# A change to a kernel

A Trainium2 kernel in raw Bass. Each change is traced through the code before it is run; then its result is given, and at the end why.

## The inputs

From the reference program:

~~~python
D_MODEL = 1024
BATCH = 1
SEQ = 1024
DEPTH = 2
GRID_W = 64
CTX_LEN = 256
EPS = 1e-6
NEG_INF = -1e30
HEAD_DIM = 64
N_Q_HEADS = (D_MODEL // 2) // HEAD_DIM
N_KV_HEADS = N_Q_HEADS // 4
Q_GROUP = N_Q_HEADS // N_KV_HEADS
WINDOW = 128
BLOCK = 128
ROPE_BASE = 10000.0
ATT_WIDTH = N_Q_HEADS * HEAD_DIM
KV_WIDTH = N_KV_HEADS * HEAD_DIM
GM_WIDTH = D_MODEL // 2
GM_GROUPS = 8
GM_GROUP_DIM = GM_WIDTH // GM_GROUPS
CHUNK = 128
Q_END = ATT_WIDTH
KV_END = Q_END + 2 * KV_WIDTH
IN_WIDTH = KV_END + 2 * GM_WIDTH
MIX_WIDTH = ATT_WIDTH + GM_WIDTH
POOL_SIZES = (2, 4, 8, 16)
POOL_GROUPS = len(POOL_SIZES)
POOL_GROUP_DIM = D_MODEL // POOL_GROUPS
D_FF_DENSE = 256 * ((8 * D_MODEL // 3 + 255) // 256)
N_EXPERTS = 8
TOP_K = 2
D_FF_EXPERT = 7 * D_MODEL // 2
N_EVEN = (DEPTH + 1) // 2
N_ODD = DEPTH // 2
kernel_name = "hybrid_window_gmlp_pool_moe_dit"
_drawn_inputs = setup_inputs
def setup_inputs(seed: int = 0) -> dict:
    key = jax.random.key(seed)
    ks = jax.random.split(key, 24)
    D = D_MODEL
    f32 = jnp.float32
    nrm = lambda k, shp, s: jax.random.normal(k, shp, f32) * s
    return {
        "x": nrm(ks[0], (BATCH, SEQ, D), 1.0),
        "c": nrm(ks[1], (BATCH, D), 1.0),
        "ctx": nrm(ks[2], (BATCH, CTX_LEN, D), 1.0),
        "c_ctx": nrm(ks[3], (D,), 1.0),
        "w_ada": nrm(ks[4], (DEPTH, D, 6 * D), D ** -0.5),
        "b_ada": nrm(ks[5], (DEPTH, 6 * D), 0.02),
        "w_in": nrm(ks[6], (N_EVEN, D, IN_WIDTH), D ** -0.5),
        "attn_sink": nrm(ks[7], (N_EVEN, N_Q_HEADS), 1.0),
        "gm_gain": 1.0 + nrm(ks[8], (N_EVEN, GM_WIDTH), 0.1),
        "gm_w_s": nrm(ks[9], (N_EVEN, GM_GROUPS, CHUNK, CHUNK), CHUNK ** -0.5),
        "gm_b_s": 1.0 + nrm(ks[10], (N_EVEN, GM_GROUPS, CHUNK), 0.1),
        "w_out": nrm(ks[11], (N_EVEN, MIX_WIDTH, D), MIX_WIDTH ** -0.5),
        "ffn_w_gate": nrm(ks[12], (N_EVEN, D, D_FF_DENSE), D ** -0.5),
        "ffn_w_up": nrm(ks[13], (N_EVEN, D, D_FF_DENSE), D ** -0.5),
        "ffn_w_down": nrm(ks[14], (N_EVEN, D_FF_DENSE, D), D_FF_DENSE ** -0.5),
        "pool_w": nrm(ks[15], (N_ODD, POOL_GROUPS, POOL_GROUP_DIM, POOL_GROUP_DIM), POOL_GROUP_DIM ** -0.5),
        "pool_scale": 1.0 + nrm(ks[16], (N_ODD, D), 0.1),
        "router_w": nrm(ks[17], (N_ODD, D, N_EXPERTS), D ** -0.5),
        "moe_w_gate": nrm(ks[18], (N_ODD, N_EXPERTS, D, D_FF_EXPERT), D ** -0.5),
        "moe_w_up": nrm(ks[19], (N_ODD, N_EXPERTS, D, D_FF_EXPERT), D ** -0.5),
        "moe_w_down": nrm(ks[20], (N_ODD, N_EXPERTS, D_FF_EXPERT, D), D_FF_EXPERT ** -0.5),
        "final_gain": 1.0 + nrm(ks[21], (D,), 0.1),
    }
def setup_inputs(seed=0):
    import zlib
    import numpy as np
    out = dict(_drawn_inputs(seed))
    spreads = {}
    factors = {'attn_sink': 31.127}
    for name, (base, spread) in spreads.items():
        noise = np.random.default_rng([zlib.crc32(name.encode()), seed]).standard_normal(out[name].shape)
        drawn = base * np.exp(spread * noise) if base else spread * noise
        out[name] = __import__('jax').numpy.asarray(drawn.astype(out[name].dtype))
    for name, factor in factors.items():
        out[name] = (out[name] * factor).astype(out[name].dtype)
    return out
~~~

## The kernel

This version passes the check below. Parts that the changes do not touch are left out, as marked.

~~~python
from contextlib import ExitStack
import numpy as np
import concourse.bass as bass
from concourse import mybir
P = 128
D = 1024
SEQ = 1024
CTX_LEN = 256
DEPTH = 2
GRID_W = 64
EPS = 1e-6
NEG_INF = -1e30
HEAD = 64
# ... lines 14 to 17 left out
GM_GROUPS = 8
# ... lines 19 to 24 left out
TOP_K = 2
REST_VECTORS = [(0, v) for v in range(2, 6)] + [(1, v) for v in range(6)]
KD = D // P
TX = SEQ // P
TC = CTX_LEN // P
CHUNK_FF = 256
FB = CHUNK_FF // P
TOKENS = 512
TILES_PASS = TOKENS // P
ROUND = 16
WIDTHS = (128, 144, 160) + tuple(range(256, TOKENS + 1, ROUND))
MAX_PASSES = N_EXPERTS + (TOP_K * SEQ - N_EXPERTS) // TOKENS
MAX_PASSES_PAD = 16
SLOT_TILES = MAX_PASSES * TILES_PASS
LISTED_TILES = SLOT_TILES + TILES_PASS
def constants():
    f = np.float32
    out = {"ident": np.eye(P, dtype=f), "ones": np.ones((P, P), f)}
    axis = HEAD // 2
# ... lines 44 to 57 left out
    tile = [slice(i * P, (i + 1) * P) for i in range(TX)]
    out["band"] = np.stack([full[:, tile[i], tile[i]] for i in (0, 1, TX - 1)], 1)
# ... lines 60 to 65 stand in the diff
    return {name: np.ascontiguousarray(a) for name, a in out.items()}
def phase_semaphores(nc, ctx, phase):
# ... lines 68 to 71 left out
    def sem(name):
        used.append(nc.alloc_semaphore(f"{phase}_{name}"))
        return used[-1]
    ctx.callback(clear)
    return sem
def modulation_phase(nc, mod, dram, keep):
    F, R = mybir.dt.float32, mybir.dt.float32r
    ACT, ALU = mybir.ActivationFunctionType, mybir.AluOpType
    ctx = ExitStack()
    with ctx:
        def sb(n, s, d=F):
            return ctx.enter_context(nc.sbuf_tensor(f"mod_{n}", s, d))
        def ps(n, s):
            bank = ctx.enter_context(nc.psum_tensor(f"mod_{n}_ps", [P, 512], F))
# ... lines 86 to 88 left out
        sem = phase_semaphores(nc, ctx, "mod")
        WBUF = 2
# ... lines 91 to 97 left out
        square = sb("square", [P, D])
        sums = sb("sums", [P, TX + TC])
        mean = sb("mean", [P, TX + TC])
        root = sb("root", [P, TX + TC])
        rstd = sb("rstd", [P, TX + TC])
# ... lines 103 to 105 left out
        turn_ps = [ps(f"turn{i}", [P, TOKENS]) for i in range(3)]
        small_ld, x_ld = sem("small_ld"), [sem(f"x_ld{i}") for i in range(3)]
        w_ld = [sem(f"w_ld{i}") for i in range(WBUF)]
        silu, lhs, wide_mm, wide_out, col_mm, col_out = (
            sem(n) for n in ("silu", "lhs", "wide_mm", "wide_out", "col_mm", "col_out"))
        squared, rooted, dchain, normed = sem("squared"), sem("rooted"), sem("dchain"), sem("normed")
        turned, whole, rounded, split = sem("turned"), sem("whole"), sem("rounded"), sem("split")
        CHUNKS = 2 * D // 512
        GROUPS = [(0, 4, 0), (4, 4, 0), (TX, TC, 2)]
        block = ctx.enter_context(nc.Block())
        @block.sync
        def _(sp):
            sp.dma_start(c_col[:, 0, :], mod["c"].rearrange("a (k p) -> p (a k)", p=P)).then_inc(small_ld, 16)
            sp.dma_start(c_col[:, 1, :], mod["c_ctx"].rearrange("(k p) -> p k", p=P)).then_inc(small_ld, 16)
            sp.dma_start(keep["ident"][:, :], dram["ident"]).then_inc(small_ld, 16)
            for n in range(CHUNKS):
                if n >= WBUF:
                    sp.wait_ge(wide_out, n - WBUF + 1)
                s = slice(n * 512, (n + 1) * 512)
                sp.dma_start(w_sb[n % WBUF][:, :, :], mod["w_ada"][0, :, s].rearrange("(k p) f -> p k f", p=P))\
                  .then_inc(w_ld[n % WBUF], 16)
                sp.dma_start(b_sb[n % WBUF][:, :], mod["b_ada"][0, s].partition_broadcast(P)).then_inc(w_ld[n % WBUF], 16)
        @block.gpsimd
        def _(pool):
            x_tiles = mod["x"].rearrange("a (t p) d -> p (a t) d", p=P)
            pool.dma_start(x_sb[:, 0:4, :], x_tiles[:, 0:4, :]).then_inc(x_ld[0], 16)
            pool.dma_start(x_sb[:, 4:TX, :], x_tiles[:, 4:TX, :]).then_inc(x_ld[1], 16)
            pool.dma_start(x_sb[:, TX:TX + TC, :], mod["ctx"].rearrange("a (t p) d -> p (a t) d", p=P)).then_inc(x_ld[2], 16)
# ... lines 134 to 173 left out
        def _(act):
# ... lines 175 to 188 left out
            for first, tiles, col in GROUPS:
                w = tiles * P
                for k in range(KD):
# ... lines 192 to 194 left out
                    act.activation(x_full[:, i % 2, 0:w], turn_ps[i % 3][:, 0:w], ACT.Identity,
                                   scale=keep["attn_cols"][:, col, k:k + 1], bias=keep["attn_cols"][:, col + 1, k:k + 1])\
# ... lines 197 to 238 left out
def projection_phase(nc, w_in, dram, keep):
    F, R = mybir.dt.float32, mybir.dt.float32r
    ACT, ALU = mybir.ActivationFunctionType, mybir.AluOpType
    ctx = ExitStack()
    with ctx:
        def sb(n, s, d=F):
            return ctx.enter_context(nc.sbuf_tensor(f"proj_{n}", s, d))
        def ps(n, s):
            bank = ctx.enter_context(nc.psum_tensor(f"proj_{n}_ps", [P, 512], F))
# ... lines 248 to 250 left out
        sem = phase_semaphores(nc, ctx, "proj")
# ... lines 252 to 262 left out
        square = sb("square", [P, W])
        out_ps = [ps(f"out{i}", [P, W]) for i in range(4)]
        turn_ps = [ps(f"turn{i}", [P, 4, P]) for i in range(2)]
        tab_ld, raw_ld = sem("tab_ld"), [sem(f"raw_ld{i}") for i in range(2)]
        rounded, split, mm, turned, turned_out, ready, chain, squared = (
            sem(n) for n in ("rounded", "split", "mm", "turned", "turned_out", "ready", "chain", "squared"))
# ... lines 269 to 275 left out
        block = ctx.enter_context(nc.Block())
# ... lines 277 to 358 left out
            def link(ins):
                chain_n[0] += 1
                ins.then_inc(chain, 1)
                dve.wait_ge(chain, chain_n[0])
# ... lines 363 to 416 left out
        def _(pool):
            pool.wait_ge(turned_out, len(turns))
def attention_phase(nc, sink, w_ada, dram, keep):
    F, R = mybir.dt.float32, mybir.dt.float32r
    ACT, ALU, AX = mybir.ActivationFunctionType, mybir.AluOpType, mybir.AxisListType
    ctx = ExitStack()
    with ctx:
        def sb(n, s, d=F):
            return ctx.enter_context(nc.sbuf_tensor(f"att_{n}", s, d))
        def ps(n, s):
            return ctx.enter_context(nc.psum_tensor(f"att_{n}_ps", s, F))
        sem = phase_semaphores(nc, ctx, "att")
# ... lines 429 to 435 left out
        zeros = sb("zeros", [P, D // 2])
        zeroed, cleared = sem("zeroed"), sem("cleared")
# ... lines 438 to 440 left out
        sink_exp, sums, total, inverse = ([sb(f"{n}{i}", [P, 1]) for i in range(3)] for n in ("sink_exp", "sums", "total", "inverse"))
# ... lines 442 to 446 left out
        turn_ps = ps("turn", [P, 1024])
        out_ps = [ps(f"out{i}", [P, 512]) for i in range(2)]
        ld, made, scored, chain, minus_ok, exp_ok = (sem(n) for n in ("ld", "made", "scored", "chain", "minus", "exp"))
        turned, copied, valued, scaled, inverse_ok, written = (
            sem(n) for n in ("turned", "copied", "valued", "scaled", "inverse_ok", "written"))
# ... lines 452 to 455 left out
        block = ctx.enter_context(nc.Block())
# ... lines 457 to 477 left out
        def _(pool):
            pool.memset(zeros[:, :], 0.0).then_inc(zeroed, 1)
# ... lines 480 to 535 left out
            def link(ins):
                chain_n[0] += 1
                ins.then_inc(chain, 1)
                dve.wait_ge(chain, chain_n[0])
# ... lines 540 to 620 left out
def modulation_rest_phase(nc, b_ada, w_out, dram, keep):
    F = mybir.dt.float32
    ACT, ALU = mybir.ActivationFunctionType, mybir.AluOpType
    ctx = ExitStack()
    with ctx:
        def sb(n, s):
            return ctx.enter_context(nc.sbuf_tensor(f"rest_{n}", s, F))
        sem = phase_semaphores(nc, ctx, "rest")
# ... lines 629 to 636 left out
        ld, row_mm, row_out, col_mm, biased, stored = (
            sem(n) for n in ("ld", "row_mm", "row_out", "col_mm", "biased", "stored"))
# ... lines 639 to 642 left out
        block = ctx.enter_context(nc.Block())
# ... lines 644 to 676 left out
        def _(act):
            for b in range(BLOCKS):
                act.wait_ge(raw_ld[b % 2], 16 * (b // 2 + 1))
                act.activation(keep["w_out_hi"][:, b * KB:(b + 1) * KB, :], raw[b % 2][:, :, :], ACT.Copy).then_inc(rounded, 1)
        @block.vector
        def _(dve):
# ... lines 683 to 695 left out
            for at, i in enumerate(columns):
                layer, vec = REST_VECTORS[i]
                cols = keep["ffn_cols"] if layer == 0 else keep["moe_cols"]
                slot, added = {3: (1, 0.0), 4: (0, 1.0), 5: (2, 0.0)}[vec]
                dve.scalar_tensor_tensor(cols[:, slot, :], col_ps[:, at, :], added, col_bias[:, at, :], ALU.add, ALU.add)
def mixer_output_phase(nc, gm, dram, keep):
    F, R = mybir.dt.float32, mybir.dt.float32r
    ACT, ALU = mybir.ActivationFunctionType, mybir.AluOpType
    ctx = ExitStack()
    with ctx:
        def sb(n, s, d=F):
            return ctx.enter_context(nc.sbuf_tensor(f"mix_{n}", s, d))
        def ps(n, s):
            bank = ctx.enter_context(nc.psum_tensor(f"mix_{n}_ps", [P, 512], F))
# ... lines 710 to 712 left out
        sem = phase_semaphores(nc, ctx, "mix")
# ... lines 714 to 716 left out
        bias = sb("bias", [P, GM_GROUPS])
        gain = sb("gain", [P, GM])
        mean, root, rstd = sb("mean", [P, TX]), sb("root", [P, TX]), sb("rstd", [P, TX])
# ... lines 720 to 726 left out
        x_norm = [sb(f"x_norm{i}", [P, D]) for i in range(2)]
        square = sb("square", [P, D])
        ssum, smean, sroot, srstd = (sb(n, [P, TX]) for n in ("ssum", "smean", "sroot", "srstd"))
        gm_ps = [ps(f"gm{i}", [P, TX, HEAD]) for i in range(2)]
        turn_ps = [ps(f"turn{i}", [P, 4, P]) for i in range(2)]
        y_ps = [ps(f"y{i}", [P, 512]) for i in range(4)]
        ld, x_ld = sem("ld"), [sem(f"x_ld{i}") for i in range(2)]
        w_turned, w_copied, chain, rooted, v_ok, mixed, gm_ok = (
            sem(n) for n in ("w_turned", "w_copied", "chain", "rooted", "v_ok", "mixed", "gm_ok"))
        turned, cat_rounded, cat_split, y_mm, y_read, x_ok, squared, s_mean, s_root, s_rstd, x_normed = (
            sem(n) for n in ("turned", "cat_rounded", "cat_split", "y_mm", "y_read", "x_ok", "squared", "s_mean", "s_root",
                             "s_rstd", "x_normed"))
        x_st = [sem(f"x_st{i}") for i in range(2)]
        mean_ok = sem("mean_ok")
# ... lines 741 to 743 left out
        block = ctx.enter_context(nc.Block())
        x_tiles = gm["x"].rearrange("a (t p) d -> (a t) p d", p=P)
        @block.sync
        def _(sp):
            sp.dma_start(w_s[:, :, :], gm["w_s"].rearrange("a g t s -> t (a g) s")).then_inc(ld, 16)
            sp.dma_start(bias[:, :], gm["b_s"].rearrange("a g t -> t (a g)")).then_inc(ld, 16)
            sp.dma_start(gain[:, :], gm["gain"][0, :].partition_broadcast(P)).then_inc(ld, 16)
            for t in range(TX):
                if t >= 2:
                    sp.wait_ge(x_ok, t - 1)
                sp.dma_start(x_in[t % 2][:, :], x_tiles[t]).then_inc(x_ld[t % 2], 16)
        @block.gpsimd
        def _(pool):
            for t in range(TX):
                pool.wait_ge(x_normed, t + 1)
                pool.dma_start(dram["x1"][t * P:(t + 1) * P, :], x_new[t % 2][:, :]).then_inc(x_st[t % 2], 16)
                pool.dma_start(dram["xn"][t * P:(t + 1) * P, :], x_norm[t % 2][:, :]).then_inc(x_st[t % 2], 16)
            for i in range(2):
                pool.wait_ge(x_st[i], 32 * (TX // 2))
# ... lines 763 to 802 left out
        def _(act):
# ... lines 804 to 816 left out
            def norm(t):
                act.wait_ge(x_ok, t + 1)
                if t:
                    act.wait_ge(squared, t)
                act.activation(square[:, :], x_new[t % 2][:, :], ACT.Square, accum_out=ssum[:, t:t + 1]).then_inc(squared, 1)
                act.wait_ge(s_mean, t + 1)
                act.activation(sroot[:, t:t + 1], smean[:, t:t + 1], ACT.Sqrt).then_inc(s_root, 1)
                act.wait_ge(s_rstd, t + 1)
                if t >= 2:
                    act.wait_ge(x_st[t % 2], 32 * (t // 2))
                act.activation(x_norm[t % 2][:, :], x_new[t % 2][:, :], ACT.Copy, scale=srstd[:, t:t + 1]).then_inc(x_normed, 1)
# ... lines 828 to 833 left out
        def _(dve):
            chain_n = [0]
            def link(ins):
                chain_n[0] += 1
                ins.then_inc(chain, 1)
                dve.wait_ge(chain, chain_n[0])
# ... lines 840 to 858 left out
            def add(t):
                dve.wait_ge(y_mm, t + 1)
                if t:
                    dve.wait_ge(x_ok, t)
# ... lines 863 to 865 left out
                x.then_inc(y_read, 1)
                dve.wait_ge(y_read, t + 1)
                dve.wait_ge(x_ld[t % 2], 16 * (t // 2 + 1))
                if t >= 2:
                    dve.wait_ge(x_st[t % 2], 32 * (t // 2))
                    dve.wait_ge(x_normed, t - 1)
                dve.tensor_tensor(x_new[t % 2][:, :], gated[:, :], x_in[t % 2][:, :], ALU.add).then_inc(x_ok, 1)
            def norm(t):
                dve.wait_ge(squared, t + 1)
                dve.tensor_scalar(smean[:, t:t + 1], ssum[:, t:t + 1], 1.0 / D, EPS, ALU.mult, ALU.add).then_inc(s_mean, 1)
                dve.wait_ge(s_root, t + 1)
                dve.reciprocal(srstd[:, t:t + 1], sroot[:, t:t + 1]).then_inc(s_rstd, 1)
# ... lines 878 to 882 left out
            for t in range(TX):
                if t + 1 < TX:
# ... lines 885 to 891 stand in the diff
    with ctx:
        def sb(n, s, d=F):
            return ctx.enter_context(nc.sbuf_tensor(f"pool_{n}", s, d))
        def ps(n, s):
            bank = ctx.enter_context(nc.psum_tensor(f"pool_{n}_ps", [P, 512], F))
# ... lines 897 to 899 left out
        sem = phase_semaphores(nc, ctx, "pool")
        G = len(POOL_SIZES)
        GD = D // G
        band = sb("band", [P, G, 3, P])
        edge = sb("edge", [P, G, 2, P])
        weights = sb("weights", [P, G, GD // P, GD])
        shift, scale, gate, scales = (sb(n, [P, D]) for n in ("shift", "scale", "gate", "scales"))
        y_in = sb("y_in", [P, TX, D])
# ... lines 908 to 928 stand in the diff
            for t in range(TX):
                sp.dma_start(x[:, t, :], dram["x1"][t * P:(t + 1) * P, :]).then_inc(y_ld[t], 16)
                sp.dma_start(y_in[:, t, :], dram["y_dense"][t * P:(t + 1) * P, :]).then_inc(y_ld[t], 16)
                if t == 0:
                    for i, to in enumerate((shift, scale)):
                        sp.dma_start(to[:, :], dram["pool_mod"][i, :].partition_broadcast(P)).then_inc(mod_ld, 16)
# ... lines 935 to 941 stand in the diff
        def _(pool):
            for t in range(TX):
                pool.wait_ge(y_ld[t], 32)
# ... lines 945 to 954 stand in the diff
                pe.wait_ge(h_ok, min(t + 2, TX))
                if t:
                    pe.wait_ge(copied, 2 * t)
                which = 0 if t == 0 else 2 if t == TX - 1 else 1
                for g in range(G):
# ... lines 960 to 965 left out
                    if g % 2:
                        m.then_inc(diffed, 1)
            def turn(t):
                for half in range(2):
                    pe.wait_ge(copied, 2 * t + half + 1)
                    if t:
                        pe.wait_ge(turned_out, 2 * t + half - 1)
                    for j in range(4):
                        k = 4 * half + j
                        m = pe.transpose(turn_ps[half][:, j, :], diff[t % 2][:, k * P:(k + 1) * P], ident[:, :])
# ... lines 976 to 981 stand in the diff
                    bank = y_ps[2 * (t % 2) + g * GD // 512]
                    at = g * GD % 512
                    for c in range(GD // P):
# ... lines 985 to 991 stand in the diff
                    difference(t + 1)
                turn(t)
                if t:
                    project(t - 1)
# ... lines 996 to 1007 stand in the diff
                    if t >= 2:
                        act.wait_ge(turned, 2 * (t - 1))
                    act.activation(diff[t % 2][:, half * 512:(half + 1) * 512], diff_ps[half][:, :], ACT.Copy)\
                       .then_inc(copied, 1)
            def copy_turned(t):
                for half in range(2):
                    act.wait_ge(turned, 2 * t + half + 1)
                    if t >= 2:
                        act.wait_ge(y_mm, t - 1)
                    act.activation(diff_t[t % 2][:, 4 * half:4 * half + 4, :], turn_ps[half][:, :, :], ACT.Copy)\
# ... lines 1018 to 1033 stand in the diff
                if t:
                    norm(t - 1)
            norm(TX - 1)
        @block.vector
        def _(dve):
            chain_n = [0]
            def link(ins):
# ... lines 1041 to 1064 stand in the diff
                for half in range(2):
                    cols = slice(half * 512, (half + 1) * 512)
                    m = dve.tensor_tensor(gated[:, cols], y_ps[2 * (t % 2) + half][:, :], scales[:, cols], ALU.mult)
                m.then_inc(y_read, 1)
# ... lines 1069 to 1075 stand in the diff
    ctx = ExitStack()
    with ctx:
        def sb(n, s, d=F):
            return ctx.enter_context(nc.sbuf_tensor(f"route_{n}", s, d))
        def ps(n, s):
            bank = ctx.enter_context(nc.psum_tensor(f"route_{n}_ps", [P, 512], F))
# ... lines 1082 to 1084 left out
        sem = phase_semaphores(nc, ctx, "route")
        E = N_EXPERTS
        router = sb("router", [P, KD, E])
        before = sb("before", [P, P])
        ones = sb("ones", [P, P])
# ... lines 1090 to 1096 stand in the diff
        best_at = sb("best_at", [P, TX, E], mybir.dt.uint32)
        best_f = sb("best_f", [P, TX, E])
        chosen = [sb(f"chosen{i}", [P, TX, E]) for i in range(TOP_K)]
# ... lines 1100 to 1108 left out
        slot_f = sb("slot_f", [P, TOP_K, TX])
# ... lines 1110 to 1112 left out
        M = MAX_PASSES_PAD
        started, ended, here, part, counts = (sb(n, [P, M, E]) for n in ("started", "ended", "here", "part", "counts"))
# ... lines 1115 to 1162 stand in the diff
                        pe.wait_ge(h_ok, i - 2)
                    for t in range(4):
                        m = pe.transpose(turn_ps[i % 3][:, t * P:(t + 1) * P], x[:, 4 * g + t, k * P:(k + 1) * P],
                                         keep["ident"][:, :])
                    m.then_inc(turned, 1)
                    if i >= 1:
                        logits_of(i - 1)
            logits_of(2 * KD - 1)
            for t in range(TX):
# ... lines 1172 to 1181 stand in the diff
                k = i % KD
                act.wait_ge(turned, i + 1)
                act.activation(h[i][:, :], turn_ps[i % 3][:, :], ACT.Identity, scale=keep["moe_cols"][:, 0, k:k + 1],
                               bias=keep["moe_cols"][:, 1, k:k + 1]).then_inc(h_ok, 1)
            act.wait_ge(gap_ok, 1)
            act.activation(gap_exp[:, :], gap[:, :], ACT.Exp).then_inc(exp_ok, 1)
        @block.vector
        def _(dve):
            chain_n = [0]
            def link(ins):
                chain_n[0] += 1
                ins.then_inc(chain, 1)
                dve.wait_ge(chain, chain_n[0])
            def over_tiles(ap):
                return ap.unsqueeze(1).to_broadcast([P, TX, E])
            for g in range(2):
# ... lines 1198 to 1204 stand in the diff
            link(m)
            for t in range(TX):
# ... lines 1207 to 1213 left out
            dve.tensor_tensor(either[:, :, :], chosen[0][:, :, :], chosen[1][:, :, :], ALU.add).then_inc(either_ok, 1)
            dve.tensor_tensor(gap[:, :], best[:, :, 1], best[:, :, 0], ALU.subtract).then_inc(gap_ok, 1)
            dve.wait_ge(exp_ok, 1)
# ... lines 1217 to 1219 left out
            dve.wait_ge(ranked, 1)
# ... lines 1221 to 1243 left out
            link(dve.scalar_tensor_tensor(slots[:, :, :], over_tiles(starts[:, :]), float(TOKENS), ranks[:, :, :],
                                          ALU.mult, ALU.add))
            for i in range(TOP_K):
# ... lines 1247 to 1252 stand in the diff
            dve.tensor_tensor(started[:, :, :], by_pass, by_expert(starts[:, :]), ALU.is_ge)
            dve.tensor_tensor(ended[:, :, :], by_pass, by_expert(ends[:, :]), ALU.is_lt)
            link(dve.tensor_tensor(part[:, :, :], by_expert(starts[:, :]), by_pass, ALU.subtract))
# ... lines 1256 to 1262 left out
            dve.reduce_sum(table_f[:, 0, :], part[:, :, :], AX.X)
            link(dve.tensor_tensor(above[:, :, :], count[:, :].unsqueeze(2).to_broadcast([P, M, len(WIDTHS)]),
                                   width_of[:, :].unsqueeze(1).to_broadcast([P, M, len(WIDTHS)]), ALU.is_gt))
# ... lines 1266 to 1271 stand in the diff
    ctx = ExitStack()
    with ctx:
        def sb(n, s, d=F):
            return ctx.enter_context(nc.sbuf_tensor(f"out_{n}", s, d))
        sem = phase_semaphores(nc, ctx, "out")
# ... lines 1277 to 1279 left out
        square = sb("square", [P, D])
        result = [sb(f"result{i}", [P, D]) for i in range(2)]
        sums, mean, root, rstd = (sb(n, [P, TX]) for n in ("sums", "mean", "root", "rstd"))
        ld, x_ok, squared, mean_ok, rooted, ready, done, chain = (
            sem(n) for n in ("ld", "x_ok", "squared", "mean_ok", "rooted", "ready", "done", "chain"))
        x_ld = [sem(f"x_ld{t}") for t in range(TX)]
        y_ld = [sem(f"y_ld{t}") for t in range(TX)]
        stored = [sem(f"stored{i}") for i in range(2)]
        block = ctx.enter_context(nc.Block())
        @block.sync
        def _(sp):
            sp.dma_start(gain[:, :], final_gain.partition_broadcast(P)).then_inc(ld, 16)
            for t in range(TX):
                sp.dma_start(x[:, t, :], dram["x3"][t * P:(t + 1) * P, :]).then_inc(x_ld[t], 16)
            rows = out.rearrange("a (t p) d -> (a t) p d", p=P)
            for t in range(TX):
                sp.wait_ge(done, t + 1)
                sp.dma_start(rows[t], result[t % 2][:, :]).then_inc(stored[t % 2], 16)
            for i in range(2):
                sp.wait_ge(stored[i], 16 * (TX // 2))
        @block.gpsimd
        def _(pool):
            for t in range(TX):
                for i in range(TOP_K):
                    pool.indirect_dma_start(y[:, t, i, :], None, dram["y"],
                                            bass.IndirectOffsetOnAxis(ap=keep["slot"][:, i, t:t + 1], axis=0)).then_inc(y_ld[t], 16)
        @block.scalar
        def _(act):
            for t in range(TX):
                act.wait_ge(x_ok, t + 1)
                if t:
                    act.wait_ge(squared, t)
                act.activation(square[:, :], x[:, t, :], ACT.Square, accum_out=sums[:, t:t + 1]).then_inc(squared, 1)
                act.wait_ge(mean_ok, t + 1)
                act.activation(root[:, t:t + 1], mean[:, t:t + 1], ACT.Sqrt).then_inc(rooted, 1)
        @block.vector
        def _(dve):
# ... lines 1317 to 1324 left out
            def norm(t):
                dve.wait_ge(squared, t + 1)
                dve.tensor_scalar(mean[:, t:t + 1], sums[:, t:t + 1], 1.0 / D, EPS, ALU.mult, ALU.add).then_inc(mean_ok, 1)
                dve.wait_ge(rooted, t + 1)
                dve.reciprocal(rstd[:, t:t + 1], root[:, t:t + 1]).then_inc(ready, 1)
                dve.wait_ge(ready, t + 1)
                if t >= 2:
                    dve.wait_ge(stored[t % 2], 16 * (t // 2))
                dve.scalar_tensor_tensor(result[t % 2][:, :], x[:, t, :], rstd[:, t:t + 1], gain[:, :], ALU.mult, ALU.mult)\
                   .then_inc(done, 1)
# ... lines 1335 to 1340 left out
def expert_mlp_phase(nc, name, shape, weights, columns, ident, rows_of, y_rows, table, prepare=None, gate_row=None):
    F, R = mybir.dt.float32, mybir.dt.float32r
    ACT, ALU, AX = mybir.ActivationFunctionType, mybir.AluOpType, mybir.AxisListType
# ... lines 1344 to 1347 left out
        def sb(n, s, d=F):
            return ctx.enter_context(nc.sbuf_tensor(f"{name}_{n}", s, d))
# ... lines 1350 to 1354 left out
        sem = phase_semaphores(nc, ctx, name)
# ... lines 1356 to 1374 left out
        x_loaded, all_stored = (sem(n) for n in ("x_ld", "all_st"))
# ... lines 1376 to 1381 left out
        y_done, y_added, y_turned, y_left, y_right = (sem(n) for n in ("y_mm", "y_add", "y_t2", "y_l", "y_r"))
# ... lines 1383 to 1387 left out
        block = ctx.enter_context(nc.Block())
# ... lines 1389 to 1921 left out
            each_width(dve, "dve", one_pass)
def backbone(nc, a, tables, out):
# ... lines 1924 to 1930 stand in the diff
        outer.enter_context(nc.allow_non_contiguous_dma(reason="small vectors and tables, one number to a partition"))
        def sb(stack, n, s, d=F):
            return stack.enter_context(nc.sbuf_tensor(n, s, d))
        keep = {
            "ident": sb(outer, "ident", [P, P]),
# ... lines 1936 to 1938 left out
            "slot": sb(outer, "slot", [P, TOP_K, TX], I),
            "token_of": sb(outer, "token_of", [P, LISTED_TILES], I),
            "token_now": sb(outer, "token_now", [P, TILES_PASS], I),
            "tokens": sb(outer, "tokens", [P, TX], I),
# ... lines 1943 to 1950 stand in the diff
            keep["attn_cols"] = left.enter_context(nc.sbuf_tensor("attn_cols", [P, 4, KD], F))
            keep["c_silu"] = left.enter_context(nc.sbuf_tensor("c_silu", [P, 2, KD], F))
            with right:
# ... lines 1954 to 1963 left out
                keep["gate0"] = left.enter_context(nc.sbuf_tensor("gate0", [P, D], F))
                keep["att"] = left.enter_context(nc.sbuf_tensor("att", [P, Q_HEADS // 2, SEQ], F))
                with nc.sbuf_tensor("mod_sum", [P, len(REST_VECTORS), D], F) as keep["mod_sum"]:
# ... lines 1967 to 1972 left out
        def tile_rows(y):
            return lambda p, t: y[bass.ds((p * TILES_PASS + t) * P, P), :]
        def token_tile(pool, p, t, to):
# ... lines 1976 to 1991 stand in the diff
            pool.sem_inc(gathered, 1)
# ... lines 1993 to 1999 stand in the diff
        "moe_w_gate", "moe_w_up", "moe_w_down", "final_gain"]
def kernel(**inputs):
# ... lines 2002 to 2007 left out
        return nc.dram_tensor(name, a.shape, mybir.dt.from_np(a.dtype), kind="ExternalInput").ap()
    for name in _INS:
        aps[name] = declare(f"in_{name}", np.ascontiguousarray(inputs[name]))
    for name, table in constants().items():
# ... lines 2012 to 2016 left out
~~~

## The check

Each version is built for the chip and then run in the instruction-level simulator with its race detector on. The run must end, and the outputs must be finite and agree with the reference within bounds. A version can fail by a data race, a semaphore race, a deadlock, NaN or inf, wrong values, a read of memory that it has not written, or a refusal by the build. The simulator fills memory that was never written with NaN and refuses most reads of bytes that still belong to an earlier tile. The race detector takes semaphore waits and drains, with what follows from them, as order. Queue order serves between TensorE's matmuls and transposes, except in the row-tile case below; on another engine it does not order a compute instruction's write after an earlier compute instruction's read, whatever the distance. It also counts as data races, when nothing orders them, two engines on one PSUM bank and 32-partition quadrant, reads included; two matmuls from different row tiles of one tiling mode into one bank and quadrant; and two Pool instructions in which different Q7 cores both read or both write the same 16 partitions, the cores being counted from each operand's start partition. A wait on an engine's compute instruction covers its earlier compute instructions. Most reads of SBUF or PSUM bytes last written under another tensor's name are refused, padding included.

## Change 1, to the kernel above

~~~diff
--- before.py
+++ after.py
@@ -60,6 +60,8 @@
     out["edge"] = np.stack([full[:, tile[0], tile[1]], full[:, tile[1], tile[0]]], 1)
     out["before"] = np.triu(np.ones((P, P), f), 1)
     out["count_up"] = np.arange(MAX_PASSES_PAD, dtype=f)
+    out["lanes"] = np.arange(P, dtype=f)
+    out["tile_starts"] = np.arange(LISTED_TILES + 1, dtype=f) * f(P)
     out["width_starts"] = np.array((0,) + WIDTHS[:-1], f)
     out["half_starts"] = (np.arange(TOKENS // ROUND) * 2 * ROUND).astype(f)
     out["tokens"] = (np.arange(TX)[None, :] * P + np.arange(P)[:, None]).astype(np.int32)
@@ -885,7 +887,7 @@
                     rest_cat(t + 1)
                 add(t)
                 norm(t)
-def pool_phase(nc, pool_w, pool_scale, ident, dram):
+def pool_phase(nc, pool_w, pool_scale, ident, dram, x_norm):
     F = mybir.dt.float32
     ACT, ALU = mybir.ActivationFunctionType, mybir.AluOpType
     ctx = ExitStack()
@@ -908,21 +910,20 @@
         x = sb("x", [P, TX, D])
         h = sb("h", [P, TX, D])
         scaled = sb("scaled", [P, D])
-        square = sb("square", [P, D])
+        square = [sb(f"square{i}", [P, D]) for i in range(2)]
         diff = [sb(f"diff{i}", [P, D]) for i in range(2)]
         diff_t = [sb(f"diff_t{i}", [P, KD, P]) for i in range(2)]
         gated = sb("gated", [P, D])
-        x_norm = [sb(f"x_norm{i}", [P, D]) for i in range(2)]
         sums, mean, root, rstd = (sb(n, [P, 2 * TX]) for n in ("sums", "mean", "root", "rstd"))
         diff_ps = [ps(f"diff{i}", [P, 512]) for i in range(2)]
         turn_ps = [ps(f"turn{i}", [P, 4, P]) for i in range(2)]
         y_ps = [ps(f"y{i}", [P, 512]) for i in range(4)]
         turned, turned_out = sem("turned"), sem("turned_out")
-        ld, mod_ld, out_ld, y_ld, x_st = sem("ld"), sem("mod_ld"), sem("out_ld"), [sem(f"y_ld{t}") for t in range(TX)], [sem(f"x_st{i}") for i in range(2)]
-        chain, x_sum, squared, rooted, ready, scaled_ok, h_ok = (
-            sem(n) for n in ("chain", "x_sum", "squared", "rooted", "ready", "scaled_ok", "h_ok"))
-        mean_ok, diffed, copied, y_mm, y_read, x_ok, normed = (
-            sem(n) for n in ("mean_ok", "diffed", "copied", "y_mm", "y_read", "x_ok", "normed"))
+        ld, w_ld, mod_ld, out_ld, x_st = (sem(n) for n in ("ld", "w_ld", "mod_ld", "out_ld", "x_st"))
+        y_ld = [sem(f"y_ld{t}") for t in range(TX)]
+        squared, mean_ok, rooted, ready = ([sem(f"{n}{i}") for i in range(2)] for n in ("squared", "mean", "rooted", "ready"))
+        chain, x_sum, scaled_ok, h_ok, diffed, copied, y_mm, y_read, x_ok, normed = (
+            sem(n) for n in ("chain", "x_sum", "scaled_ok", "h_ok", "diffed", "copied", "y_mm", "y_read", "x_ok", "normed"))
         block = ctx.enter_context(nc.Block())
         @block.sync
         def _(sp):
@@ -935,7 +936,8 @@
                 if t == 1:
                     sp.dma_start(band[:, :, :, :], dram["band"].rearrange("g e s t -> s g e t")).then_inc(ld, 16)
                     sp.dma_start(edge[:, :, :, :], dram["edge"].rearrange("g e s t -> s g e t")).then_inc(ld, 16)
-                    sp.dma_start(weights[:, :, :, :], pool_w.rearrange("a g (c p) d -> p (a g) c d", p=P)).then_inc(ld, 16)
+                if t == 2:
+                    sp.dma_start(weights[:, :, :, :], pool_w.rearrange("a g (c p) d -> p (a g) c d", p=P)).then_inc(w_ld, 16)
             sp.dma_start(gate[:, :], dram["pool_mod"][2, :].partition_broadcast(P)).then_inc(out_ld, 16)
             sp.dma_start(scales[:, :], pool_scale[0, :].partition_broadcast(P)).then_inc(out_ld, 16)
         @block.gpsimd
@@ -945,10 +947,9 @@
                 pool.tensor_tensor(x[:, t, :], x[:, t, :], y_in[:, t, :], ALU.add).then_inc(x_sum, 1)
             for t in range(TX):
                 pool.wait_ge(normed, t + 1)
-                pool.dma_start(dram["x3"][t * P:(t + 1) * P, :], x[:, t, :]).then_inc(x_st[t % 2], 16)
-                pool.dma_start(dram["xn"][t * P:(t + 1) * P, :], x_norm[t % 2][:, :]).then_inc(x_st[t % 2], 16)
-            for i in range(2):
-                pool.wait_ge(x_st[i], 32 * (TX // 2))
+                pool.dma_start(dram["x3"][t * P:(t + 1) * P, :], x[:, t, :]).then_inc(x_st, 16)
+                pool.dma_start(dram["xn"][t * P:(t + 1) * P, :], x_norm[:, t, :]).then_inc(x_st, 16)
+            pool.wait_ge(x_st, 32 * TX)
         @block.tensor
         def _(pe):
             def difference(t):
@@ -976,6 +977,8 @@
                     m.then_inc(turned, 1)
             def project(t):
                 pe.wait_ge(turned_out, 2 * t + 2)
+                if t == 0:
+                    pe.wait_ge(w_ld, 16)
                 if t >= 2:
                     pe.wait_ge(y_read, t - 1)
                 for g in range(G):
@@ -985,7 +988,7 @@
                         m = pe.matmul(bank[:, at:at + GD], diff_t[t % 2][:, g * GD // P + c, :], weights[:, g, c, :],
                                       start=(c == 0), stop=(c == GD // P - 1))
                 m.then_inc(y_mm, 1)
-            pe.wait_ge(ld, 48)
+            pe.wait_ge(ld, 32)
             difference(0)
             for t in range(TX):
                 if t + 1 < TX:
@@ -996,12 +999,16 @@
             project(TX - 1)
         @block.scalar
         def _(act):
-            def sum_squares(i, source):
-                if i:
-                    act.wait_ge(squared, i)
-                act.activation(square[:, :], source, ACT.Square, accum_out=sums[:, i:i + 1]).then_inc(squared, 1)
-                act.wait_ge(mean_ok, i + 1)
-                act.activation(root[:, i:i + 1], mean[:, i:i + 1], ACT.Sqrt).then_inc(rooted, 1)
+            def sum_squares(which, t):
+                i = which * TX + t
+                if t:
+                    act.wait_ge(squared[which], t)
+                act.activation(square[which][:, :], x[:, t, :], ACT.Square, accum_out=sums[:, i:i + 1]).then_inc(squared[which], 1)
+                act.wait_ge(mean_ok[which], t + 1)
+                act.activation(root[:, i:i + 1], mean[:, i:i + 1], ACT.Sqrt).then_inc(rooted[which], 1)
+            def first_norm(t):
+                act.wait_ge(x_sum, t + 1)
+                sum_squares(0, t)
             def copy(t):
                 for half in range(2):
                     act.wait_ge(diffed, 2 * t + half + 1)
@@ -1018,16 +1025,15 @@
                        .then_inc(turned_out, 1)
             def norm(t):
                 act.wait_ge(x_ok, t + 1)
-                sum_squares(TX + t, x[:, t, :])
-                act.wait_ge(ready, TX + t + 1)
-                if t >= 2:
-                    act.wait_ge(x_st[t % 2], 32 * (t // 2))
-                act.activation(x_norm[t % 2][:, :], x[:, t, :], ACT.Copy, scale=rstd[:, TX + t:TX + t + 1]).then_inc(normed, 1)
-            for t in range(TX):
-                act.wait_ge(x_sum, t + 1)
-                sum_squares(t, x[:, t, :])
+                sum_squares(1, t)
+                act.wait_ge(ready[1], t + 1)
+                act.activation(x_norm[:, t, :], x[:, t, :], ACT.Copy, scale=rstd[:, TX + t:TX + t + 1]).then_inc(normed, 1)
+            for t in range(3):
+                first_norm(t)
             copy(0)
             for t in range(TX):
+                if t + 3 < TX:
+                    first_norm(t + 3)
                 if t + 1 < TX:
                     copy(t + 1)
                 copy_turned(t)
@@ -1041,24 +1047,28 @@
                 chain_n[0] += 1
                 ins.then_inc(chain, 1)
                 dve.wait_ge(chain, chain_n[0])
-            def norm(i):
-                dve.wait_ge(squared, i + 1)
-                dve.tensor_scalar(mean[:, i:i + 1], sums[:, i:i + 1], 1.0 / D, EPS, ALU.mult, ALU.add).then_inc(mean_ok, 1)
-                dve.wait_ge(rooted, i + 1)
-                dve.reciprocal(rstd[:, i:i + 1], root[:, i:i + 1]).then_inc(ready, 1)
-                dve.wait_ge(ready, i + 1)
+            def norm(which, t):
+                i = which * TX + t
+                dve.wait_ge(squared[which], t + 1)
+                dve.tensor_scalar(mean[:, i:i + 1], sums[:, i:i + 1], 1.0 / D, EPS, ALU.mult, ALU.add).then_inc(mean_ok[which], 1)
+                dve.wait_ge(rooted[which], t + 1)
+                dve.reciprocal(rstd[:, i:i + 1], root[:, i:i + 1]).then_inc(ready[which], 1)
+                dve.wait_ge(ready[which], t + 1)
             def modulate(t):
-                norm(t)
+                norm(0, t)
                 if t:
                     dve.wait_ge(h_ok, t)
                 link(dve.scalar_tensor_tensor(scaled[:, :], x[:, t, :], rstd[:, t:t + 1], scale[:, :], ALU.mult, ALU.mult))
                 dve.tensor_tensor(h[:, t, :], scaled[:, :], shift[:, :], ALU.add).then_inc(h_ok, 1)
             dve.wait_ge(mod_ld, 32)
             link(dve.tensor_scalar(scale[:, :], scale[:, :], 1.0, None, ALU.add))
+            for t in range(3):
+                modulate(t)
             for t in range(TX):
-                modulate(t)
-            dve.wait_ge(out_ld, 32)
-            for t in range(TX):
+                if t + 3 < TX:
+                    modulate(t + 3)
+                if t == 0:
+                    dve.wait_ge(out_ld, 32)
                 dve.wait_ge(y_mm, t + 1)
                 if t:
                     dve.wait_ge(x_ok, t)
@@ -1069,7 +1079,7 @@
                 dve.wait_ge(y_read, t + 1)
                 link(dve.tensor_tensor(gated[:, :], gated[:, :], gate[:, :], ALU.mult))
                 dve.tensor_tensor(x[:, t, :], x[:, t, :], gated[:, :], ALU.add).then_inc(x_ok, 1)
-                norm(TX + t)
+                norm(1, t)
 def routing_phase(nc, router_w, dram, keep):
     F, I = mybir.dt.float32, mybir.dt.int32
     ACT, ALU, AX = mybir.ActivationFunctionType, mybir.AluOpType, mybir.AxisListType
@@ -1090,7 +1100,7 @@
         expert_of = sb("expert_of", [P, E])
         pass_of = sb("pass_of", [P, MAX_PASSES_PAD])
         logits_t = sb("logits_t", [E, SEQ])
-        x = sb("x", [P, TX, D])
+        x = keep["xn_rows"]
         h = [sb(f"h{i}", [P, TOKENS]) for i in range(2 * KD)]
         logits = sb("logits", [P, TX, E])
         best = sb("best", [P, TX, E])
@@ -1115,48 +1125,45 @@
         count, above, table_f = sb("count", [P, M]), sb("above", [P, M, len(WIDTHS)]), sb("table_f", [P, 2, M])
         width_of = sb("width_of", [P, len(WIDTHS)])
         half_of, halves = sb("half_of", [P, TOKENS // ROUND]), sb("halves", [P, E, TOKENS // ROUND])
-        zeros = sb("zeros", [P, LISTED_TILES], I)
+        lanes, tile_starts = sb("lanes", [P, P]), sb("tile_starts", [P, LISTED_TILES + 1])
+        from_tile = sb("from_tile", [P, TOP_K * TX, LISTED_TILES + 1])
+        in_tile = sb("in_tile", [P, TOP_K * TX, LISTED_TILES])
+        on_lane = sb("on_lane", [P, TOP_K * TX, P])
+        tile_no, lane_no = sb("tile_no", [P, TOP_K * TX]), sb("lane_no", [P, TOP_K * TX])
+        token_f = sb("token_f", [P, TX])
         turn_ps = [ps(f"turn{i}", [P, TOKENS]) for i in range(3)]
         logit_t_ps = [ps(f"logit_t{g}", [P, TOKENS]) for g in range(2)]
         logit_ps = ps("logit", [P, TX, E])
         rank_ps = ps("rank", [P, TX * E])
         total_ps = ps("total", [P, TX * E])
-        x_ld = [sem(f"x_ld{g}") for g in range(2)]
-        ld, turned, h_ok, logit_mm, chain, exp_ok, either_ok, ranked, slots_ok, zeroed, cleared = (
+        list_ps = turn_ps[0]
+        ld, turned, h_ok, logit_mm, chain, exp_ok, either_ok, ranked, slots_ok, placed, listed = (
             sem(n) for n in ("ld", "turned", "h_ok", "logit_mm", "chain", "exp_ok", "either_ok", "ranked",
-                             "slots_ok", "zeroed", "cleared"))
-        gap_ok, logit_t_mm, logit_t_out = sem("gap_ok"), sem("logit_t_mm"), sem("logit_t_out")
+                             "slots_ok", "placed", "listed"))
+        gap_ok, logit_t_mm, logit_t_out, router_ld = (sem(n) for n in ("gap_ok", "logit_t_mm", "logit_t_out", "router_ld"))
         block = ctx.enter_context(nc.Block())
         @block.sync
         def _(sp):
-            for g in range(2):
-                sp.dma_start(x[:, 4 * g:4 * g + 4, :], dram["xn"][g * TOKENS:(g + 1) * TOKENS, :].rearrange("(t p) d -> p t d", p=P))\
-                  .then_inc(x_ld[g], 16)
+            sp.dma_start(router[:, :, :], router_w.rearrange("a (k p) e -> p (a k) e", p=P)).then_inc(router_ld, 16)
             for to, name in ((before[:, :], "before"), (ones[:, :], "ones"), (keep["tokens"][:, :], "tokens")):
                 sp.dma_start(to, dram[name]).then_inc(ld, 16)
             sp.dma_start(expert_of[:, :], dram["count_up"][0:E].partition_broadcast(P)).then_inc(ld, 16)
             sp.dma_start(pass_of[:, :], dram["count_up"][0:M].partition_broadcast(P)).then_inc(ld, 16)
             sp.dma_start(width_of[:, :], dram["width_starts"].partition_broadcast(P)).then_inc(ld, 16)
             sp.dma_start(half_of[:, :], dram["half_starts"].partition_broadcast(P)).then_inc(ld, 16)
-            sp.dma_start(router[:, :, :], router_w.rearrange("a (k p) e -> p (a k) e", p=P)).then_inc(ld, 16)
-            sp.wait_ge(zeroed, 1)
-            sp.dma_start(dram["slot_token"].rearrange("(p c) o -> p (c o)", p=P), zeros[:, :]).then_inc(cleared, 16)
-            sp.wait_ge(cleared, 16)
-        @block.gpsimd
-        def _(pool):
-            pool.memset(zeros[:, :], 0).then_inc(zeroed, 1)
+            sp.dma_start(lanes[:, :], dram["lanes"].partition_broadcast(P)).then_inc(ld, 16)
+            sp.dma_start(tile_starts[:, :], dram["tile_starts"].partition_broadcast(P)).then_inc(ld, 16)
         @block.tensor
         def _(pe):
             def logits_of(i):
                 g, k = divmod(i, KD)
                 if i == 0:
-                    pe.wait_ge(ld, 16 * 8)
+                    pe.wait_ge(router_ld, 16)
                 pe.wait_ge(h_ok, i + 1)
                 m = pe.matmul(logit_t_ps[g][0:E, :], router[:, k, :], h[i][:, :], start=(k == 0), stop=(k == KD - 1))
                 if k == KD - 1:
                     m.then_inc(logit_t_mm, 1)
             for g in range(2):
-                pe.wait_ge(x_ld[g], 16)
                 for k in range(KD):
                     i = g * KD + k
                     if i >= 3:
@@ -1172,10 +1179,16 @@
                 pe.wait_ge(logit_t_out, t // 4 + 1)
                 m = pe.transpose(logit_ps[:, t, :], logits_t[:, t * P:(t + 1) * P], keep["ident"][0:E, 0:E])
             m.then_inc(logit_mm, 1)
+            pe.wait_ge(ld, 16 * 9)
             pe.wait_ge(either_ok, 1)
             flat = either[:, :, :].rearrange("p t e -> p (t e)")
             pe.matmul(rank_ps[:, :], before[:, :], flat, start=True, stop=True)
             pe.matmul(total_ps[:, :], ones[:, :], flat, start=True, stop=True).then_inc(ranked, 1)
+            pe.wait_ge(placed, 1)
+            for m in range(TOP_K * TX):
+                last = pe.matmul(list_ps[:, 0:LISTED_TILES], on_lane[:, m, :], in_tile[:, m, :], start=(m == 0),
+                                 stop=(m == TOP_K * TX - 1))
+            last.then_inc(listed, 1)
         @block.scalar
         def _(act):
             for i in range(2 * KD):
@@ -1198,7 +1211,8 @@
                 dve.wait_ge(logit_t_mm, g + 1)
                 dve.tensor_copy(logits_t[:, g * TOKENS:(g + 1) * TOKENS], logit_t_ps[g][0:E, :]).then_inc(logit_t_out, 1)
             dve.wait_ge(logit_mm, 1)
-            dve.wait_ge(ld, 16 * 8)
+            dve.wait_ge(ld, 16 * 9)
+            dve.tensor_copy(token_f[:, :], keep["tokens"][:, :])
             link(dve.tensor_copy(logits[:, :, :], logit_ps[:, :, :]))
             for t in range(TX):
                 m = dve.max(best[:, t, :], logits[:, t, :])
@@ -1247,6 +1261,18 @@
                 link(dve.tensor_tensor(picked[:, :, :], slots[:, :, :], chosen[i][:, :, :], ALU.mult))
                 link(dve.reduce_sum(slot_f[:, i, :], picked[:, :, :], AX.X))
             dve.tensor_copy(keep["slot"][:, :, :], slot_f[:, :, :]).then_inc(slots_ok, 1)
+            M2, L = TOP_K * TX, LISTED_TILES
+            slot_row = slot_f[:, :, :].rearrange("p i t -> p (i t)")
+            link(dve.tensor_tensor(from_tile[:, :, :], slot_row.unsqueeze(2).to_broadcast([P, M2, L + 1]),
+                                   tile_starts[:, :].unsqueeze(1).to_broadcast([P, M2, L + 1]), ALU.is_ge))
+            dve.tensor_tensor(in_tile[:, :, :], from_tile[:, :, 0:L], from_tile[:, :, 1:L + 1], ALU.subtract)
+            link(dve.reduce_sum(tile_no[:, :], from_tile[:, :, 1:L + 1], AX.X))
+            link(dve.scalar_tensor_tensor(lane_no[:, :], tile_no[:, :], float(-P), slot_row, ALU.mult, ALU.add))
+            for i in range(TOP_K):
+                dve.tensor_tensor(in_tile[:, i * TX:(i + 1) * TX, :], in_tile[:, i * TX:(i + 1) * TX, :],
+                                  token_f[:, :].unsqueeze(2).to_broadcast([P, TX, L]), ALU.mult)
+            dve.tensor_tensor(on_lane[:, :, :], lane_no[:, :].unsqueeze(2).to_broadcast([P, M2, P]),
+                              lanes[:, :].unsqueeze(1).to_broadcast([P, M2, P]), ALU.is_equal).then_inc(placed, 1)
             by_pass = pass_of[:, :].unsqueeze(2).to_broadcast([P, M, E])
             def by_expert(ap):
                 return ap.unsqueeze(1).to_broadcast([P, M, E])
@@ -1266,6 +1292,8 @@
             link(dve.reduce_sum(table_f[:, 1, :], above[:, :, :], AX.X))
             link(dve.tensor_copy(table_f[:, 0, M - 1:M], ends[:, E - 1:E]))
             dve.tensor_copy(keep["table"][:, :, :], table_f[0:1, :, :])
+            dve.wait_ge(listed, 1)
+            dve.tensor_copy(keep["token_of"][:, :], list_ps[:, 0:LISTED_TILES])
 def output_phase(nc, final_gain, dram, keep, out):
     F = mybir.dt.float32
     ACT, ALU = mybir.ActivationFunctionType, mybir.AluOpType
@@ -1924,7 +1952,7 @@
     F, R, I = mybir.dt.float32, mybir.dt.float32r, mybir.dt.int32
     dram = dict(tables)
     for name, shape, dtype in (("pool_mod", [4, D], F), ("x1", [SEQ, D], F), ("x3", [SEQ, D], F), ("xn", [SEQ, D], F),
-                               ("y_dense", [SEQ, D], F), ("y", [SLOT_TILES * P, D], F), ("slot_token", [LISTED_TILES * P, 1], I)):
+                               ("y_dense", [SEQ, D], F), ("y", [SLOT_TILES * P, D], F)):
         dram[name] = nc.dram_tensor(f"scratch_{name}", shape, dtype).ap()
     outer = ExitStack()
     with outer:
@@ -1943,8 +1971,6 @@
             "table": sb(outer, "table", [1, 2, MAX_PASSES_PAD], I),
         }
         picked = outer.enter_context(nc.semaphore("picked"))
-        scattered = outer.enter_context(nc.semaphore("scattered"))
-        listed = outer.enter_context(nc.semaphore("listed"))
         gathered = outer.enter_context(nc.semaphore("gathered"))
         right, right_short, left, tokens_side = ExitStack(), ExitStack(), ExitStack(), ExitStack()
         with left:
@@ -1976,16 +2002,9 @@
             return pool.dma_start(to, dram["xn"][(p * TILES_PASS + t) * P:(p * TILES_PASS + t + 1) * P, :])
         expert_mlp_phase(nc, "ffn", (SEQ // TOKENS, FF_DENSE // CHUNK_FF), (a["ffn_w_gate"], a["ffn_w_up"], a["ffn_w_down"]),
                          keep["ffn_cols"], keep["ident"], token_tile, tile_rows(dram["y_dense"]), None)
-        pool_phase(nc, a["pool_w"], a["pool_scale"], keep["ident"], dram)
-        routing_phase(nc, a["router_w"], dram, keep)
-        def list_slots(pool):
-            for i in range(TOP_K):
-                for t in range(TX):
-                    pool.indirect_dma_start(dram["slot_token"], bass.IndirectOffsetOnAxis(ap=keep["slot"][:, i, t:t + 1], axis=0),
-                                            keep["tokens"][:, t:t + 1], None).then_inc(scattered, 16)
-            pool.wait_ge(scattered, 16 * TOP_K * TX)
-            pool.dma_start(keep["token_of"][:, :], dram["slot_token"].rearrange("(c p) o -> p (c o)", p=P)).then_inc(listed, 16)
-            pool.wait_ge(listed, 16)
+        with nc.sbuf_tensor("xn_rows", [P, TX, D], F) as keep["xn_rows"]:
+            pool_phase(nc, a["pool_w"], a["pool_scale"], keep["ident"], dram, keep["xn_rows"])
+            routing_phase(nc, a["router_w"], dram, keep)
         def slot_tile(pool, p, t, to):
             pool.tensor_copy(keep["token_now"][:, t:t + 1], keep["token_of"][:, bass.ds(p * TILES_PASS + t, 1)]).then_inc(picked, 1)
             pool.wait_ge(picked, p * TILES_PASS + t + 1)
@@ -1993,7 +2012,7 @@
             return pool.indirect_dma_start(to, None, dram["xn"], bass.IndirectOffsetOnAxis(ap=keep["token_now"][:, t:t + 1], axis=0))
         experts = tuple(w.rearrange("a e r c -> (a e) r c") for w in (a["moe_w_gate"], a["moe_w_up"], a["moe_w_down"]))
         expert_mlp_phase(nc, "moe", (MAX_PASSES, FF_EXPERT // CHUNK_FF), experts, keep["moe_cols"], keep["ident"], slot_tile,
-                         tile_rows(dram["y"]), keep["table"], list_slots, dram["pool_mod"][3, :])
+                         tile_rows(dram["y"]), keep["table"], None, dram["pool_mod"][3, :])
         output_phase(nc, a["final_gain"], dram, keep, out)
 _INS = ["x", "c", "ctx", "c_ctx", "w_ada", "b_ada", "w_in", "attn_sink", "gm_gain", "gm_w_s", "gm_b_s", "w_out",
         "ffn_w_gate", "ffn_w_up", "ffn_w_down", "pool_w", "pool_scale", "router_w",
~~~

### Trace

**Step 1. The hunks in order.**
- `constants()`: new tables `lanes` (128 floats) and `tile_starts` (49 floats).
- `pool_phase`: takes `x_norm` as an argument; `square` becomes two buffers; the local `x_norm` pair goes.
- Pool semaphores: one `x_st`, a new `w_ld`; `squared`, `mean_ok`, `rooted`, `ready` become pairs, index 0 for the first norm and 1 for the second.
- Pool loads: `weights` moves to t == 2 on `w_ld`; PE waits `ld` 32 and, in `project(0)`, `w_ld` 16.
- Pool stores: both on `x_st`, one final wait of `32 * TX`.
- Pool ACT: three `first_norm` up front, then `first_norm(t + 3)` inside the loop.
- Pool DVE: three `modulate` up front, then `modulate(t + 3)` inside the loop that also ends with `norm(1, t)`.
- Routing: `x` is `keep["xn_rows"]`; the x loads, `zeros` and the Pool block go; slot listing becomes DVE masks plus 16 matmuls into `turn_ps[0]`; `router_ld` is split from `ld`, now 9 loads.
- `backbone`: `slot_token`, `scattered`, `listed`, `list_slots` go; `xn_rows` wraps the pool and routing phases.

**Step 2. Space.** MAX_PASSES is 8 + 2040 // 512 = 11, so LISTED_TILES is 48. Pool phase in KiB per partition: band 6, edge 4, weights 8, four rows 16, `y_in`, `x`, `h` 96, `scaled` 4, `square` 8, `diff` 8, `diff_t` 8, `gated` 4, which is 162. With `xn_rows` at 32 it is 194, plus about one for the small `keep` tensors. The Trainium skill's SBUF page gives about 208 usable, so it fits. Routing gains about 15 KiB of masks and tables beside `h` at 32 and `xn_rows`, well below that.

**Step 3. Pool loads and stores.** `ld` carries band and edge, 32; `pe.wait_ge(ld, 32)` matches the full total. `w_ld` carries one DMA, 16. Both `x_st` DMAs of a tile sum to 32, eight tiles to 256, and only the complete total is waited for, so no partial completion can stand in for another. `x_norm[:, t, :]` is a separate slice per tile, so dropping the `x_st` wait on ACT leaves no reuse hazard.

**Step 4. The first norms before the loops.** ACT runs `first_norm(0)`: Square raises `squared[0]` to 1, then it waits `mean_ok[0]` >= 1. DVE in `modulate(0)` waits `squared[0]` >= 1, raises `mean_ok[0]` to 1, and waits `rooted[0]` >= 1, which ACT's Sqrt gives. Tiles 1 and 2 go the same way. Then `mean_ok[0]` is 3 and `h_ok` reaches 3.

**Step 5. Loop trip 0.** ACT calls `first_norm(3)` and waits `mean_ok[0]` >= 4. DVE calls `modulate(3)` first in its trip 0, which gives 4. ACT proceeds to `copy(1)`, which needs `diffed` 4, from PE's `difference(1)`; that needs `h_ok` 3 and `copied` 2 from `copy(0)`. Both are available. `copy_turned(0)` needs `turned` 2 from PE's `turn(0)`, which needs `copied` 2. At t = 0 ACT calls no `norm`. ACT enters trip 1.

DVE in trip 0 waits `out_ld`, then `y_mm` >= 1. PE issues `project(0)` in its trip 1, after `difference(2)`, needing `h_ok` 4 and `copied` 4, and after `turn(1)`, needing `copied` 4 and `turned_out` up to 2. ACT's and DVE's trip 0 have supplied all of these (`copy(1)` gives `copied` 4, `modulate(3)` gives `h_ok` 4). So `y_mm` reaches 1, and DVE computes `gated`, raises `x_ok` to 1 and enters `norm(1, 0)`.

**Step 6. Can `norm(1, 0)` on DVE finish?** Its first line is `dve.wait_ge(squared[which], t + 1)`, that is `squared[1]` >= 1. The only increments of `squared[1]` come from `sum_squares(1, t)` inside ACT's `norm(t)`. ACT calls `norm(t - 1)` under `if t:` at the end of a trip, so `norm(0)` is the last call of ACT's trip 1. Ahead of it in that trip stand `first_norm(4)`, `copy(2)` and `copy_turned(1)`.

`first_norm(4)` waits `x_sum` >= 5, which Pool gives by itself, runs its Square once `squared[0]` >= 4, and then meets `act.wait_ge(mean_ok[which], t + 1)`: `mean_ok[0]` >= 5. The increments of `mean_ok[0]` come only from DVE's `norm(0, t)`, called from `modulate(t)`. DVE has by then issued `modulate(0)` to `modulate(3)`, hence 4. The fifth is in `modulate(4)`, the opening of DVE's trip 1, behind `norm(1, 0)`.

So ACT holds at `mean_ok[0]` >= 5 with the value 4, and DVE holds at `squared[1]` >= 1 with the value 0. Each awaited increment lies behind the other engine's wait in its own program.

**Step 7. Could some other path break this cycle?** Semaphore pairs are separate, so `squared[0]` cannot satisfy `squared[1]`. No other engine increments either one in the printed lines. PE does not help: it can issue `project(0)`, but then `difference(3)` needs `copied` 6 from ACT's `copy(2)`, behind the stuck wait. Pool stores wait for `normed`, also from ACT. The old order had no such loop, since all eight first norms were finished on both engines before any second norm began.

**Step 8. The remaining places.** Routing masks: `from_tile[l] - from_tile[l + 1]` is 1 only in the slot's tile, `tile_no` counts starts 1 to 48, `lane_no` is slot minus 128 times that, and the matmul sum places token t * 128 + p at (lane, tile); empty slots stay 0. Values below 5632 are exact in fp32.

The `ld` count is 3 + 4 + 2 = 9. `turn_ps[0]` was last read by ACT for i = 15, and `logits_of(15)` waits `h_ok` >= 16 on PE before the list matmuls, so that bank is free. `in_tile` is written before `on_lane`, whose increment of `placed` covers it. `token_of` is copied after `listed`. `xn_rows` is written in the pool phase under the same name. The end of a block, which would order the phases, is not in the printed lines.

**Step 9. Weighing.** The listing arithmetic, counts and space hold. The cycle in step 6 does not depend on timing: every schedule reaches ACT's `first_norm(4)` and DVE's `norm(1, 0)`, and no printed increment releases either. It comes in the pool phase, before routing runs. The forecast is that the run stops with ACT and DVE waiting on each other.

Verdict before the run: it deadlocks (chance of passing: 3 in 100).

### Result

The version deadlocked.

~~~text
DeadlockException: Deadlock detected!
simulate(): machine quiescent with 8 timeline(s) still parked — deadlock:
  Core 0: ACT waits for DVE, DVE waits for ACT.
  The program has branches, so an instruction said to be still to come may never run.
  Core 0: ACT is stuck at I-9117 (Activation, kernel.py:1008): pool_mean0 (Sem119) is 4 and must be >= 5. DVE I-9318 (TensorScalarPtr, kernel.py:1053) would add 1, but comes 3 instructions after I-9313, where DVE is stuck; 3 more instructions would add to it.
  Core 0: DVE is stuck at I-9313 (TensorScalarPtr, kernel.py:1053): pool_squared1 (Sem118) is 0 and must be >= 1. ACT I-9129 (Activation, kernel.py:1006) would add 1, but comes 7 instructions after I-9117, where ACT is stuck; 7 more instructions would add to it.
  Core 0: SP is stuck at I-9456 (EventSemaphore, just after kernel.py:942): barrier_Pool_Activation_PE_DVE_SP_release (Sem97) is 0 and must be >= 1. PL I-9459 (EventSemaphore, just before kernel.py:72) would add 4, but comes 19 instructions after I-8777, where PL is stuck; 7 more instructions would add to it.
  Core 0: PL is stuck at I-8777 (DMACopy, kernel.py:950): pool_normed (Sem134) is 0 and must be >= 1. ACT I-9133 (Activation, kernel.py:1030) would add 1, but comes 9 instructions after I-9117, where ACT is stuck; 7 more instructions would add to it.
  Core 0: PE is stuck at I-8874 (EventSemaphore, just before kernel.py:965): pool_h_ok (Sem128) is 4 and must be >= 5. DVE I-9325 (TensorTensor, ke
~~~

## Trying a fix

Step 6 found this fault: `pool_mean0` at 4, needing 5, is ACT's wait in `first_norm(4)`; `pool_squared1` at 0, needing 1, is DVE's in `norm(1, 0)`. The repair must make DVE run `norm(1, t - 1)` after `modulate(t + 3)`, matching ACT's order.

~~~diff
--- before.py
+++ after.py
@@ -1068,4 +1068,6 @@
                 if t + 3 < TX:
                     modulate(t + 3)
+                if t:
+                    norm(1, t - 1)
                 if t == 0:
                     dve.wait_ge(out_ld, 32)
@@ -1080,5 +1082,5 @@
                 link(dve.tensor_tensor(gated[:, :], gated[:, :], gate[:, :], ALU.mult))
                 dve.tensor_tensor(x[:, t, :], x[:, t, :], gated[:, :], ALU.add).then_inc(x_ok, 1)
-                norm(1, t)
+            norm(1, TX - 1)
 def routing_phase(nc, router_w, dram, keep):
     F, I = mybir.dt.float32, mybir.dt.int32
~~~

In trip t both engines now finish first norm t + 3 before second norm t - 1. ACT's `copy(t + 1)` and `copy_turned(t)` need only `h_ok` up to t + 3, already given, and PE's `project(t)` needs nothing behind ACT's second norm. The last `norm(1, TX - 1)` matches ACT's tail. Counts and space stay the same. The remaining risk is a fault in the routing phase, which the run has not reached, though its printed counts and waits agree. Chance of passing: 88 in 100.

The patched version passed the check.

The run confirms the order of waits and bears out the later phases in the simulator; the patched version was not run on a chip. The patch cures the fault and keeps the interleaving, but DVE's second norm now trails its tile by one trip. The forecast's "need only `h_ok` up to t + 3" is false: `copy_turned(t)` also has `act.wait_ge(y_mm, t - 1)` from t = 2, met by an earlier projection. The try's "must" is too strong: by the printed waits, calling ACT's `norm(t - 1)` ahead of `first_norm(t + 3)` would also end the cycle (not run). No further printed place needs mending.

## Why change 1 failed

The rule comes from the code and the message: each engine runs its own stream in order, so two waits whose increments each lie behind the other never end. Before the change, both engines finished all eight first norms before any second norm.

A chip would hang as well (not run): the waits are part of the program, and the Trainium skill's debugging page lists unsatisfiable semaphore waits as a cause of hangs.

The trace in hindsight. Step 6 decided it and holds. Recounted and agreeing: the 162 KiB sum in step 2, the totals 32 and 256 in step 3, and nine loads in step 8. Step 7 names `copied` 6 for `difference(3)`; the wait on `h_ok` for 5 stands ahead of it, and PE is parked there. Step 8 left the end of a block, and so the order between phases, to unseen lines. The patched version leaves the mask listing, the `turn_ps[0]` reuse and `xn_rows` alone, so its pass settles those doubts, and space, for the simulator.

To carry over. Where a change interleaves two loops that ran one after the other on two engines, write each engine's calls in program order and check, for every wait in one trip, whether its increment lies behind a wait that the other engine cannot yet leave.
